# A change to a kernel

A Trainium2 kernel in Tile for eight cores. Each change is traced through the code before it is run; then its result is given, and at the end why.

## The inputs

From the reference program:

~~~python
D_MODEL = 1024
BATCH = 1
SEQ = 1024
DEPTH = 1
CHUNK = 64
LEFT_CHUNKS = 8
BAND = (LEFT_CHUNKS + 1) * CHUNK
HEAD_DIM = 64
A_HEADS = 8
A_WIDTH = A_HEADS * HEAD_DIM
REL_CLIP = 256
B_HEADS = 4
B_QK_WIDTH = B_HEADS * 2 * HEAD_DIM
B_V_WIDTH = B_HEADS * 2 * HEAD_DIM
ROPE_THETA = 500000.0
ROT_DIM = HEAD_DIM // 4
D_FF = 2816
Q_BLOCK = 128
EPS = 1e-6
NEG = -1e30
IN_SIZES = (A_WIDTH, A_WIDTH, A_WIDTH, B_QK_WIDTH, B_QK_WIDTH, B_V_WIDTH, D_MODEL, D_MODEL)
IN_WIDTH = sum(IN_SIZES)
IN_SPLITS = np.cumsum(IN_SIZES)[:-1].tolist()
kernel_name = 'hybrid_chunk_diff_macaron'
_first_inputs = setup_float32
_narrow_inputs = setup_float32
~~~

The reference program's inputs, by name, type and shape, before any split over the cores:

~~~text
x: bfloat16 [1, 1024, 1024]
g_ffn1: bfloat16 [1, 1024]
w_ffn1_gu: bfloat16 [1, 1024, 5632]
w_ffn1_down: bfloat16 [1, 2816, 1024]
g_mix: bfloat16 [1, 1024]
w_in: bfloat16 [1, 1024, 5120]
qn_a: bfloat16 [1, 64]
kn_a: bfloat16 [1, 64]
rel_bias: bfloat16 [1, 513, 8]
qn_b: bfloat16 [1, 64]
kn_b: bfloat16 [1, 64]
lambda_q1: bfloat16 [1, 64]
lambda_k1: bfloat16 [1, 64]
lambda_q2: bfloat16 [1, 64]
lambda_k2: bfloat16 [1, 64]
g_subln: bfloat16 [1, 128]
w_up_a: bfloat16 [1, 512, 1024]
w_up_b: bfloat16 [1, 512, 1024]
w_out: bfloat16 [1, 1024, 1024]
g_ffn2: bfloat16 [1, 1024]
w_ffn2_gu: bfloat16 [1, 1024, 5632]
w_ffn2_down: bfloat16 [1, 2816, 1024]
g_final: bfloat16 [1, 1024]
~~~

## The kernel

This version passes the check below.

~~~python
import math
from contextlib import ExitStack
import numpy as np
import concourse.bass as bass
from concourse import mybir
DT = mybir.dt
AF = mybir.ActivationFunctionType
ALU = mybir.AluOpType
AX = mybir.AxisListType
F32, F32R, BF16 = DT.float32, DT.float32r, DT.bfloat16
GROUPS = [list(range(8))]
ALL = ("core_a", "core_b", "hbm")
EPS = 1e-6
NEG = -1e30
D = 1024
FF = 352
MT = [(0, 128), (128, 128), (256, 96)]
def input_shard_spec():
    return {
        "w_ffn1_down": (None, ALL, None),
        "w_ffn2_down": (None, ALL, None),
        "rel_bias": (None, None, ALL),
    }
def _constants():
    ident = np.eye(128, dtype=np.float32)
    block = np.kron(np.eye(2, dtype=np.float32), np.ones((64, 64), np.float32))
    comb = np.tile(np.eye(64, dtype=np.float32), (2, 2))
    ones = np.ones((128, 128), np.float32)
    rot = np.zeros((128, 128), np.float32)
    for i in range(8):
        rot[64 + 8 + i, 64 + i] = -1.0
        rot[64 + i, 64 + 8 + i] = 1.0
    mats = np.concatenate([ident, block, comb, ones, rot], axis=1)
    pos = np.arange(1024, dtype=np.float32)
    inv = (np.float32(500000.0) ** (-np.arange(0, 16, 2, dtype=np.float32) / np.float32(16))).astype(np.float32)
    ang = pos[:, None] * inv[None, :]
    cos = np.ones((128, 1024), np.float32)
    sin = np.zeros((128, 1024), np.float32)
    for i in range(16):
        cos[64 + i] = np.cos(ang[:, i % 8])
        sin[64 + i] = np.sin(ang[:, i % 8])
    return mats, np.concatenate([cos, sin], axis=1)
def kernel(tc, ins, outs):
    nc = tc.nc
    with ExitStack() as es:
        _body(tc, nc, ins, outs[0], es)
def _body(tc, nc, ins, out, es):
    V, S, G, T, SP = nc.vector, nc.scalar, nc.gpsimd, nc.tensor, nc.sync
    pid = nc.partition_id()
    mats_np, cs_np = _constants()
    mats_d = nc.inline_tensor(mats_np, name="k_mats")
    cs_d = nc.inline_tensor(cs_np, name="k_cs")
    sb = es.enter_context(tc.sbuf_pool(name="sb", bufs=1))
    ps = es.enter_context(tc.psum_pool(name="ps", bufs=1))
    dr = es.enter_context(tc.tile_pool(name="dr", bufs=1, space=bass.MemoryType.DRAM))
    x_d = ins["x"][0]
    def ps_pair(name):
        return ps.tile([128, 1024], F32, name=name, tag="sc", bufs=2)
    def ps_acc(name):
        return ps.tile([128, 512], F32, name=name, tag="acc", bufs=2)
    def ps_tp(shape, dtype, name):
        return ps.tile(shape, dtype, name=name, tag="tp", bufs=2)
    mats = sb.tile([128, 5 * 128], F32, name="mats")
    SP.dma_start(out=mats[:], in_=mats_d[:, :])
    ident = mats[:, 0:128]
    comb = mats[:, 256:384]
    ones = mats[:, 384:512]
    identb = sb.tile([128, 128], BF16, name="identb")
    V.tensor_copy(identb[:], ident)
    xts = {}
    def load_x(t):
        xt = sb.tile([128, 1024], BF16, name="xt", tag="xt", bufs=4)
        SP.dma_start(out=xt[:], in_=x_d[t * 128 : (t + 1) * 128, :])
        xts[t] = xt
    def col(src, n, name):
        b = sb.tile([128, n], BF16, name=name + "_b")
        SP.dma_start(out=b[:], in_=src.rearrange("(k p) -> p k", p=128))
        f = sb.tile([128, n], F32, name=name)
        V.tensor_copy(f[:], b[:])
        return f
    g1 = col(ins["g_ffn1"][0], 8, "g1")
    for t in range(4):
        load_x(t)
    wgu1 = sb.tile([128, 8, 2 * FF], F32R, name="wgu1", tag="slot1")
    def gu_cols(w, k, half):
        return w[0][k * 128 : (k + 1) * 128, bass.ds(pid * FF + half * 8 * FF, FF)]
    for k in range(8):
        st = sb.tile([128, 2, FF], BF16, name="stg", tag="stg", bufs=3)
        for half in range(2):
            SP.dma_start(out=st[:, half, :], in_=gu_cols(ins["w_ffn1_gu"], k, half))
        V.tensor_scalar(
            wgu1[:, k, :], st[:].rearrange("p a b -> p (a b)"), g1[:, k : k + 1], None, ALU.mult
        )
    for t in range(4, 8):
        load_x(t)
    wdn1 = sb.tile([128, 3, 1024], F32R, name="wdn1", tag="slot2")
    for m, (o, n) in enumerate(MT):
        st = sb.tile([128, 1024], BF16, name="stgd", tag="stg", bufs=3)
        SP.dma_start(out=st[:n, :], in_=ins["w_ffn1_down"][0][o : o + n, :])
        G.tensor_copy(wdn1[:n, m, :], st[:n, :])
    xo = sb.tile([128, 2, 512], BF16, name="xo")
    xv = x_d.rearrange("(c t r q) (h d) -> c t r q h d", c=2, t=4, r=8, h=2)
    for c in range(2):
        for h in range(2):
            for t in range(4):
                p0 = h * 64 + t * 16
                SP.dma_start(
                    out=xo[p0 : p0 + 16, c, :],
                    in_=x_d[bass.ds(pid * 16 + (c * 512 + t * 128), 16), h * 512 : (h + 1) * 512],
                )
    w_in = ins["w_in"][0]
    wq = sb.tile([128, 8, 256], F32R, name="wq", tag="slot3")
    wv = sb.tile([128, 8, 192], BF16, name="wv")
    pv = pid // 2
    segs = [
        (0, pid * 64, 64),
        (64, pid * 64 + 1536, 64),
        (128, pid * 64 + 512, 64),
        (192, pid * 64 + 2048, 64),
        (256, pid * 64 + 1024, 64),
        (320, pv * 128 + 2560, 128),
    ]
    for k2 in range(4):
        st = sb.tile([128, 2, 448], BF16, name="stgq", tag="stg", bufs=3)
        for d0, start, n in segs:
            SP.dma_start(
                out=st[:, :, d0 : d0 + n],
                in_=w_in[k2 * 256 : (k2 + 1) * 256, bass.ds(start, n)].rearrange("(k p) n -> p k n", p=128),
            )
        G.tensor_copy(wq[:, 2 * k2 : 2 * k2 + 2, :], st[:, :, 0:256])
        V.tensor_copy(wv[:, 2 * k2 : 2 * k2 + 2, :], st[:, :, 256:448])
    cs = sb.tile([128, 2, 1024], F32, name="cs", tag="slot4")
    SP.dma_start(out=cs[:].rearrange("p a b -> p (a b)"), in_=cs_d[:, :])
    blockr = sb.tile([128, 128], F32R, name="blockr")
    V.tensor_copy(blockr[:], mats[:, 128:256])
    rotr = sb.tile([128, 128], F32R, name="rotr")
    V.tensor_copy(rotr[:], mats[:, 512:640])
    def gain2(a, b, name, mul):
        t = sb.tile([128, 1], BF16, name=name + "_b")
        SP.dma_start(out=t[0:64, :], in_=a.rearrange("(p o) -> p o", o=1))
        SP.dma_start(out=t[64:128, :], in_=b.rearrange("(p o) -> p o", o=1))
        f = sb.tile([128, 1], F32, name=name)
        V.tensor_scalar(f[:], t[:], float(mul), None, ALU.mult)
        return f
    gq = gain2(ins["qn_a"][0], ins["qn_b"][0], "gq", 1.0)
    gk = gain2(ins["kn_a"][0], ins["kn_b"][0], "gk", 8.0)
    gmix = col(ins["g_mix"][0], 8, "gmix")
    gffn2 = col(ins["g_ffn2"][0], 8, "gffn2")
    gsub_b = sb.tile([128, 1], BF16, name="gsub_b")
    SP.dma_start(out=gsub_b[:], in_=ins["g_subln"][0].rearrange("(p o) -> p o", o=1))
    gsub = sb.tile([128, 1], F32, name="gsub")
    V.tensor_scalar(gsub[:], gsub_b[:], 0.8 * math.sqrt(128.0), None, ALU.mult)
    gfin = sb.tile([128, 512], BF16, name="gfin")
    for h in range(2):
        SP.dma_start(
            out=gfin[h * 64 : (h + 1) * 64, :],
            in_=ins["g_final"][:, h * 512 : (h + 1) * 512].to_broadcast([64, 512]),
        )
    V.tensor_scalar(gfin[:], gfin[:], 32.0, None, ALU.mult)
    lam4 = sb.tile([64, 4, 64], BF16, name="lam4")
    for i, n in enumerate(("lambda_q1", "lambda_k1", "lambda_q2", "lambda_k2")):
        SP.dma_start(out=lam4[:, i, :], in_=ins[n][:, :].to_broadcast([64, 64]))
    lpr = sb.tile([64, 2, 64], F32, name="lpr")
    V.tensor_tensor(lpr[:], lam4[:, 0::2, :], lam4[:, 1::2, :], ALU.mult)
    lsum = sb.tile([64, 2], F32, name="lsum")
    V.tensor_reduce(lsum[:], lpr[:], AX.X, ALU.add)
    lexp = sb.tile([64, 2], F32, name="lexp")
    S.activation(lexp[:], lsum[:], AF.Exp)
    neglam = sb.tile([64, 1], F32, name="neglam")
    V.tensor_tensor(neglam[:], lexp[:, 1:2], lexp[:, 0:1], ALU.subtract)
    V.tensor_scalar(neglam[:], neglam[:], 0.2, None, ALU.subtract)
    erev = dr.tile([1, 768], BF16, name="erev")
    rb = sb.tile([1, 513], BF16, name="rb", tag="ost", bufs=3)
    SP.dma_start(out=rb[:], in_=ins["rel_bias"][0].rearrange("a b -> b a"))
    er = sb.tile([1, 768], BF16, name="er", tag="biasb")
    V.tensor_copy(er[:, 0:384], rb[:, 129:513])
    V.tensor_copy(er[:, 384:768], rb[:, 512:513].to_broadcast([1, 384]))
    SP.dma_start(out=erev[:, :], in_=er[:])
    biasb = sb.tile([128, 640], BF16, name="biasb", tag="biasb")
    e0 = erev[:, 0:768]
    SP.dma_start(out=biasb[:], in_=bass.AP(e0.tensor, e0.offset, [[1, 128], [1, 640]]))
    bias = sb.tile([128, 640], F32, name="bias")
    bv = biasb[:, :]
    V.tensor_copy(bias[:], bass.AP(bv.tensor, bv.offset + 639, [list(bv.ap[0]), [-1, 640]]))
    V.memset(bias[0:64, 576:640], NEG)
    V.memset(bias[64:128, 0:64], NEG)
    half = sb.tile([128, 4], F32, name="half")
    V.memset(half[:], -0.5)
    eps64 = sb.tile([128, 1], F32, name="eps64")
    V.memset(eps64[:], 64 * EPS)
    def rstd(out_ap, ss_ap, n):
        V.tensor_scalar(out_ap, ss_ap, n * EPS, None, ALU.add)
        G.tensor_tensor(out_ap, out_ap, half[: out_ap.shape[0], : out_ap.shape[1]], ALU.pow)
    def ffn1_prep(c):
        xT = sb.tile([128, 8, 512], F32R, name="xT", tag="big16", bufs=2)
        rbc = sb.tile([128, 512], F32, name="rbc", tag="rt", bufs=2)
        pr = ps_acc("pr")
        for t in range(4):
            xt = xts[4 * c + t]
            pt = ps_tp([128, 8, 128], BF16, "pt")
            for k in range(8):
                T.transpose(pt[:, k, :], xt[:, k * 128 : (k + 1) * 128], identb[:])
            dst = xT[:, :, t * 128 : (t + 1) * 128]
            if t % 2 == 0:
                V.tensor_copy(dst, pt[:])
            else:
                S.activation(dst, pt[:], AF.Copy)
        for t in range(4):
            xt = xts[4 * c + t]
            junk = sb.tile([128, 1024], BF16, name="junk", tag="junk")
            ss = sb.tile([128, 1], F32, name="ss", tag="ss", bufs=2)
            S.activation(junk[:], xt[:], AF.Square, accum_out=ss[:])
            rstd(ss[:], ss[:], D)
            dg = sb.tile([128, 128], F32, name="dg", tag="dg", bufs=2)
            V.tensor_scalar(dg[:], ident, ss[:], 32.0, ALU.mult, ALU.mult)
            T.matmul(pr[:, t * 128 : (t + 1) * 128], lhsT=ones, rhs=dg[:], start=True, stop=True)
        V.tensor_copy(rbc[:], pr[:])
        return xT, rbc
    def gate_up(wgu, rhs, outv, dtype, rbc):
        mids = []
        for m, (o, n) in enumerate(MT):
            pp = ps_pair("pgu")
            for k in range(8):
                for half in range(2):
                    T.matmul(
                        outv(pp[:n, half * 512 : (half + 1) * 512]),
                        lhsT=wgu[:, k, half * FF + o : half * FF + o + n],
                        rhs=rhs(k),
                        start=(k == 0),
                        stop=(k == 7),
                    )
            th = sb.tile([128, 512], F32, name="th", tag="th", bufs=2)
            if rbc is not None:
                gp = sb.tile([128, 512], F32, name="gp", tag="gp", bufs=2)
                V.tensor_tensor(gp[:n], pp[:n, 0:512], rbc[:n], ALU.mult)
                gs = gp[:n]
            else:
                gs = pp[:n, 0:512]
            us = pp[:n, 512:1024]
            S.activation(th[:n], gs, AF.Tanh, scale=0.5)
            V.scalar_tensor_tensor(th[:n], th[:n], 1.0, gs, ALU.add, ALU.mult)
            if rbc is not None:
                G.tensor_tensor(th[:n], th[:n], rbc[:n], ALU.mult)
            mid = sb.tile([128, 512], dtype, name="mid", tag="mid", bufs=5)
            V.tensor_tensor(mid[:n], th[:n], us, ALU.mult)
            mids.append(mid)
        return mids
    def down_rs(wdn, mid, dtype, own):
        for h in range(2):
            part = sb.tile([128, 4, 512], dtype, name="part", tag="part", bufs=2)
            for t in range(4):
                pd = ps_acc("pd")
                for m, (o, n) in enumerate(MT):
                    T.matmul(
                        pd[:],
                        lhsT=mid[m][:n, t * 128 : (t + 1) * 128],
                        rhs=wdn[:n, m, h * 512 : (h + 1) * 512],
                        start=(m == 0),
                        stop=(m == 2),
                    )
                if t % 2 == 0:
                    S.activation(part[:, t, :], pd[:], AF.Copy)
                else:
                    V.tensor_copy(part[:, t, :], pd[:])
            dst = own[h * 64 : (h + 1) * 64, :]
            with tc.collective(
                replica_groups=GROUPS, shared_outs=[dst], shared_ins=[part[:]], sems=1
            ) as cc:
                (s,) = cc.sems
                inc = cc.remote_dma_broadcast_einops(
                    dst, part[:], remote_sem=s, reduce="R (S q) t d -> S (t q) d", op=ALU.add
                )
                cc.wait_inc(s, inc, acquire=[dst], acquire_for_writing=[part[:]])
    def all_gather(dst, src):
        with tc.collective(replica_groups=GROUPS, shared_outs=[dst], sems=1) as cc:
            (s,) = cc.sems
            inc = cc.remote_dma_broadcast_einops(dst, src, remote_sem=s, repeat="R p f -> S p R f")
            cc.wait_inc(s, inc, acquire=[dst])
    def own_rstd(xa):
        junk = sb.tile([128, 512], BF16, name="junk2", tag="junk")
        ss = sb.tile([128, 1], F32, name="ss2", tag="ss", bufs=2)
        S.activation(junk[:], xa, AF.Square, accum_out=ss[:])
        pc = ps_tp([128, 1], F32, "pc")
        T.matmul(pc[:], lhsT=comb, rhs=ss[:], start=True, stop=True)
        r = sb.tile([128, 1], F32, name="rr", tag="rr", bufs=2)
        rstd(r[:], pc[:], D)
        return r
    def norm_T(xa, gain, outs_):
        r = own_rstd(xa)
        hn = sb.tile([128, 512], F32, name="hn", tag="hn")
        V.tensor_scalar(hn[:], xa, r[:], 32.0, ALU.mult, ALU.mult)
        pt = ps_tp([128, 4, 128], F32, "pth")
        for j in range(4):
            T.transpose(pt[:, j, :], hn[:, j * 128 : (j + 1) * 128], ident)
        for o in outs_:
            for h in range(2):
                V.tensor_tensor(
                    o[:, h * 4 : (h + 1) * 4, :],
                    pt[:, :, h * 64 : (h + 1) * 64],
                    gain[:, h * 4 : (h + 1) * 4].unsqueeze(2).to_broadcast([128, 4, 64]),
                    ALU.mult,
                )
    x1 = [sb.tile([128, 512], F32, name=f"x1_{c}") for c in range(2)]
    own, x2 = x1, x1
    h2b = sb.tile([128, 8, 128], BF16, name="h2b")
    hall = [None, None]
    flat = lambda a: a
    def ffn1_gu(c, prep):
        xT, rbc = prep
        return gate_up(wgu1, lambda k: xT[:, k, :], flat, F32R, rbc)
    def own1(c):
        V.scalar_tensor_tensor(x1[c][:], own[c][:], 0.25, xo[:, c, :], ALU.mult, ALU.add)
        h2 = sb.tile([128, 8, 64], F32R, name="h2", tag="h2")
        norm_T(x1[c][:], gmix, [h2, h2b[:, :, c * 64 : (c + 1) * 64]])
        hall[c] = sb.tile([128, 8, 512], F32R, name="hall", tag="big16", bufs=2)
        all_gather(hall[c][:], h2[:].rearrange("p k j -> p (k j)"))
    T1 = [sb.tile([128, 512], F32R, name=f"T1_{c}", tag="rt", bufs=2) for c in range(2)]
    T2 = sb.tile([128, 1024], F32R, name="T2")
    vt = sb.tile([128, 8, 192], BF16, name="vt")
    def hview(hl, k):
        return hl[:, :, k * 64 : (k + 1) * 64].rearrange("p r (t q) -> p t r q", t=4)
    def hout(a):
        return a.rearrange("p (t r q) -> p t r q", t=4, r=8)
    def qkv(c):
        hl = hall[c]
        cosv = cs[:, 0, c * 512 : (c + 1) * 512]
        sinv = cs[:, 1, c * 512 : (c + 1) * 512]
        for i, (gain, dst) in enumerate(((gq, T1[c][:]), (gk, T2[:, c * 512 : (c + 1) * 512]))):
            pq = ps_acc("pq")
            for k in range(8):
                T.matmul(
                    hout(pq[:]), lhsT=wq[:, k, i * 128 : (i + 1) * 128], rhs=hview(hl, k), start=(k == 0), stop=(k == 7)
                )
            sq = sb.tile([128, 512], F32R, name="sq", tag="th", bufs=2)
            S.activation(sq[:], pq[:], AF.Square)
            pss = ps_tp([128, 512], F32, "pss")
            T.matmul(pss[:], lhsT=blockr[:], rhs=sq[:], start=True, stop=True)
            rs = sb.tile([128, 512], F32, name="rs", tag="gp", bufs=2)
            S.activation(rs[:], pss[:], AF.Ln, bias=eps64[:])
            S.activation(rs[:], rs[:], AF.Exp, scale=-0.5)
            qn = sb.tile([128, 512], F32R, name="qn", tag="qn")
            V.scalar_tensor_tensor(qn[:], pq[:], gain[:], rs[:], ALU.mult, ALU.mult)
            prt = ps_tp([128, 512], F32, "prt")
            T.matmul(prt[:], lhsT=rotr[:], rhs=qn[:], start=True, stop=True)
            qc = sb.tile([128, 512], F32, name="qc", tag="th", bufs=2)
            V.tensor_tensor(qc[:], qn[:], cosv, ALU.mult)
            rsn = sb.tile([128, 512], F32, name="rsn", tag="gp", bufs=2)
            V.tensor_tensor(rsn[:], prt[:], sinv, ALU.mult)
            V.tensor_tensor(dst, qc[:], rsn[:], ALU.add)
        hv = sb.tile([128, 8, 512], BF16, name="hv", tag="part", bufs=2)
        for k in range(8):
            G.tensor_copy(hout(hv[:, k, :]), hview(hl, k))
        for t in range(4):
            pvv = ps_tp([128, 192], F32, "pvv")
            for k in range(8):
                T.matmul(
                    pvv[:],
                    lhsT=hv[:, k, t * 128 : (t + 1) * 128],
                    rhs=wv[:, k, :],
                    start=(k == 0),
                    stop=(k == 7),
                )
            S.activation(vt[:, c * 4 + t, :], pvv[:], AF.Copy)
    rc = [None, None]
    def attention(c):
        ost = sb.tile([128, 4, 192], BF16, name="ost", tag="ost", bufs=3)
        for bl in range(4):
            b = 4 * c + bl
            for typ in range(2):
                k0 = max(0, b - 4) if typ == 0 else 0
                n = b - k0 + 1
                W = n * 128
                rows = slice(0, 64) if typ == 0 else slice(64, 128)
                psc = ps_pair("psc")
                for j in range(0, W, 512):
                    w = min(512, W - j)
                    T.matmul(
                        psc[:, j : j + w],
                        lhsT=T1[c][rows, bl * 128 : (bl + 1) * 128],
                        rhs=T2[rows, k0 * 128 + j : k0 * 128 + j + w],
                        start=True,
                        stop=True,
                    )
                nmx = sb.tile([128, 1], F32, name="nmx", tag="nmx", bufs=4)
                rsum = sb.tile([128, 1], F32, name="rsum", tag="rsum", bufs=4)
                p = sb.tile([128, 1024], BF16, name="p", tag="xt", bufs=4)
                if typ == 0:
                    sA = sb.tile([128, 640], F32, name="sA", tag="sA")
                    V.tensor_tensor(sA[:, :W], psc[:, :W], bias[:, 640 - W :], ALU.add)
                    V.tensor_reduce(nmx[:], sA[:, :W], AX.X, ALU.max, negate=True)
                    src = sA
                else:
                    V.memset(psc[0:64, W - 64 : W], NEG)
                    V.tensor_reduce(nmx[:], psc[:, :W], AX.X, ALU.max, negate=True)
                    src = psc
                S.activation(p[:, :W], src[:, :W], AF.Exp, bias=nmx[:], accum_out=rsum[:])
                ppt = ps_tp([128, 8, 128], BF16, "ppt")
                for j in range(n):
                    T.transpose(ppt[:, j, :], p[:, j * 128 : (j + 1) * 128], identb[:])
                pT = sb.tile([128, 8, 128], BF16, name="pT", tag="xt", bufs=4)
                if typ == 0:
                    V.tensor_copy(pT[:, :n, :], ppt[:, :n, :])
                else:
                    S.activation(pT[:, :n, :], ppt[:, :n, :], AF.Copy)
                dv = slice(0, 64) if typ == 0 else slice(64, 192)
                nv = dv.stop - dv.start
                po = ps_acc("po")
                for j in range(n):
                    T.matmul(
                        po[:, :nv], lhsT=pT[:, j, :], rhs=vt[:, k0 + j, dv], start=(j == 0), stop=(j == n - 1)
                    )
                rin = sb.tile([128, 1], F32, name="rin", tag="rin", bufs=4)
                V.reciprocal(rin[:], rsum[:])
                V.tensor_scalar(ost[:, bl, dv], po[:, :nv], rin[:], None, ALU.mult)
        rc[c] = sb.tile([64, 8, 192], BF16, name="rc", tag="stg", bufs=3)
        with tc.collective(replica_groups=GROUPS, shared_outs=[rc[c][:]], sems=1) as cc:
            (s,) = cc.sems
            inc = cc.remote_dma_broadcast_einops(
                rc[c][:], ost[:], remote_sem=s, rearrange="R (S q) t d -> S (t q) R d"
            )
            cc.wait_inc(s, inc, acquire=[rc[c][:]])
    wup = sb.tile([128, 8, 1024], BF16, name="wup", tag="slot1")
    wout = sb.tile([128, 8, 1024], BF16, name="wout", tag="slot2")
    hall3 = [None, None]
    def load_late():
        SP.dma_start(out=wup[:, 0:4, :], in_=ins["w_up_a"][0].rearrange("(k p) n -> p k n", p=128))
        SP.dma_start(out=wup[:, 4:8, :], in_=ins["w_up_b"][0].rearrange("(k p) n -> p k n", p=128))
        SP.dma_start(out=wout[:], in_=ins["w_out"][0].rearrange("(k p) n -> p k n", p=128))
    tg = sb.tile([128, 16, 128], DT.float16, name="tg")
    wgs = []
    def load_gate(i):
        w = sb.tile([128, 8, 256], BF16, name="wg", tag="wg", bufs=2)
        SP.dma_start(
            out=w[:], in_=w_in[:, 3072 + i * 256 : 3072 + (i + 1) * 256].rearrange("(k p) n -> p k n", p=128)
        )
        wgs.append(w)
    def gates(i):
        w = wgs[i]
        pg = ps_acc("pg")
        for m in range(2):
            for k in range(8):
                T.matmul(
                    pg[:, m * 128 : (m + 1) * 128],
                    lhsT=w[:, k, m * 128 : (m + 1) * 128],
                    rhs=h2b[:, k, :],
                    start=(k == 0),
                    stop=(k == 7),
                )
        S.activation(tg[:, 2 * i : 2 * i + 2, :].rearrange("p a b -> p (a b)"), pg[:, 0:256], AF.Tanh, scale=0.5)
    def mix(c):
        r_ = rc[c]
        ob = sb.tile([64, 4, 128], F32, name="ob", tag="hn")
        V.scalar_tensor_tensor(ob[:], r_[:, 1::2, 64:192], neglam[:], r_[:, 0::2, 64:192], ALU.mult, ALU.add)
        sq = sb.tile([64, 4, 128], F32, name="obsq", tag="th", bufs=2)
        S.activation(sq[:], ob[:], AF.Square)
        ss = sb.tile([64, 4], F32, name="obss", tag="ss", bufs=2)
        V.tensor_reduce(ss[:], sq[:], AX.X, ALU.add)
        rstd(ss[:], ss[:], 128)
        obn = sb.tile([64, 4, 128], BF16, name="obn", tag="junk")
        V.tensor_tensor(obn[:], ob[:], ss[:].unsqueeze(2).to_broadcast([64, 4, 128]), ALU.mult)
        oac = sb.tile([64, 8, 64], BF16, name="oac", tag="oac")
        G.tensor_copy(oac[:], r_[:, :, 0:64])
        pt = ps_tp([128, 8, 64], BF16, "pto")
        for j in range(4):
            T.transpose(
                pt[:, j, :],
                oac[:].rearrange("p a b -> p (a b)")[:, j * 128 : (j + 1) * 128],
                identb[0:64, 0:64],
            )
            T.transpose(pt[:, 4 + j, :], obn[:, j, :], identb[0:64, 0:64])
        oT = sb.tile([128, 8, 64], BF16, name="oT", tag="oT")
        V.tensor_copy(oT[:, 0:4, :], pt[:, 0:4, :])
        V.tensor_scalar(oT[:, 4:8, :], pt[:, 4:8, :], gsub[:], None, ALU.mult)
        pu = ps_pair("pu")
        for ab in range(2):
            for m in range(8):
                o = ab * 512 + m * 64
                for k in range(4):
                    T.matmul(
                        pu[:, o : o + 64],
                        lhsT=wup[:, ab * 4 + k, m * 128 : (m + 1) * 128],
                        rhs=oT[:, ab * 4 + k, :],
                        start=(k == 0),
                        stop=(k == 3),
                    )
        yy = [sb.tile([128, 512], F32, name="yy", tag="gp", bufs=2) for _ in range(2)]
        for ab in range(2):
            V.scalar_tensor_tensor(
                yy[ab][:].rearrange("p (m j) -> p m j", j=64),
                tg[:, ab * 8 : (ab + 1) * 8, c * 64 : (c + 1) * 64],
                1.0,
                pu[:, ab * 512 : (ab + 1) * 512].rearrange("p (m j) -> p m j", j=64),
                ALU.add,
                ALU.mult,
            )
        y = sb.tile([128, 8, 64], BF16, name="y", tag="y")
        V.tensor_tensor(y[:].rearrange("p a b -> p (a b)"), yy[0][:], yy[1][:], ALU.add)
        px = ps_acc("px")
        for k in range(8):
            for h in range(2):
                T.matmul(
                    px[h * 64 : (h + 1) * 64, :],
                    lhsT=y[:, k, :],
                    rhs=wout[:, k, h * 512 : (h + 1) * 512],
                    start=(k == 0),
                    stop=(k == 7),
                )
        V.scalar_tensor_tensor(x2[c][:], px[:], 0.5, x1[c][:], ALU.mult, ALU.add)
        h3 = sb.tile([128, 8, 64], BF16, name="h3", tag="ost", bufs=3)
        norm_T(x2[c][:], gffn2, [h3])
        hall3[c] = sb.tile([128, 8, 512], BF16, name="hall3", tag="big16", bufs=2)
        all_gather(hall3[c][:], h3[:].rearrange("p k j -> p (k j)"))
    wgu2 = sb.tile([128, 8, 2 * FF], BF16, name="wgu2", tag="slot3")
    wdn2 = sb.tile([128, 3, 1024], BF16, name="wdn2", tag="slot4")
    def load_ffn2():
        for half in range(2):
            SP.dma_start(
                out=wgu2[:, :, half * FF : (half + 1) * FF],
                in_=ins["w_ffn2_gu"][0][:, bass.ds(pid * FF + half * 8 * FF, FF)].rearrange("(k p) n -> p k n", p=128),
            )
        for m, (o, n) in enumerate(MT):
            SP.dma_start(out=wdn2[:n, m, :], in_=ins["w_ffn2_down"][0][o : o + n, :])
    def ffn2(c):
        hl = hall3[c]
        mid = gate_up(wgu2, lambda k: hview(hl, k), hout, BF16, None)
        down_rs(wdn2, mid, BF16, ownb[c])
    ownb = [sb.tile([128, 512], BF16, name=f"ownb{c}") for c in range(2)]
    def final(c):
        x3 = sb.tile([128, 512], F32, name="x3", tag="hn")
        V.scalar_tensor_tensor(x3[:], ownb[c][:], 0.25, x2[c][:], ALU.mult, ALU.add)
        r = own_rstd(x3[:])
        o = sb.tile([128, 512], BF16, name="o", tag="ost", bufs=3)
        V.scalar_tensor_tensor(o[:], x3[:], r[:], gfin[:], ALU.mult, ALU.mult)
        fin = sb.tile([128, 8, 512], BF16, name="fin", tag="big16", bufs=2)
        all_gather(fin[:], o[:])
        ov = out[0]
        for h in range(2):
            for t in range(4):
                p0 = h * 64 + t * 16
                r0 = c * 512 + t * 128
                SP.dma_start(
                    out=ov[r0 : r0 + 128, h * 512 : (h + 1) * 512].rearrange("(r q) d -> q r d", q=16),
                    in_=fin[p0 : p0 + 16, :, :],
                )
    prep0 = ffn1_prep(0)
    mid0 = ffn1_gu(0, prep0)
    prep1 = ffn1_prep(1)
    down_rs(wdn1, mid0, F32, own[0])
    mid1 = ffn1_gu(1, prep1)
    for i in range(2):
        load_gate(i)
    own1(0)
    down_rs(wdn1, mid1, F32, own[1])
    load_late()
    qkv(0)
    own1(1)
    attention(0)
    qkv(1)
    load_ffn2()
    attention(1)
    for i in range(8):
        gates(i)
        if i + 2 < 8:
            load_gate(i + 2)
    mix(0)
    mix(1)
    ffn2(0)
    final(0)
    ffn2(1)
    final(1)
~~~

## The check

Each version is built for the chip and then run in the instruction-level simulator with its race detector on. The run must end, and the outputs must be finite and agree with the reference within bounds. A version can fail by a data race, a semaphore race, a deadlock, NaN or inf, wrong values, a read of memory that it has not written, or a refusal by the build. The simulator fills memory that was never written with NaN and refuses most reads of bytes that still belong to an earlier tile. Tile gives a tile its slot at its first write; tiles of one tag take their slots in the order in which the code first writes them, while other ready work may be reordered; a deadlock over slots is found when the kernel is built.

## Change 1, to the kernel above

~~~diff
--- before.py
+++ after.py
@@ -1,5 +1,6 @@
 import math
 from contextlib import ExitStack
+import ml_dtypes
 import numpy as np
 import concourse.bass as bass
 from concourse import mybir
@@ -34,12 +35,9 @@
     pos = np.arange(1024, dtype=np.float32)
     inv = (np.float32(500000.0) ** (-np.arange(0, 16, 2, dtype=np.float32) / np.float32(16))).astype(np.float32)
     ang = pos[:, None] * inv[None, :]
-    cos = np.ones((128, 1024), np.float32)
-    sin = np.zeros((128, 1024), np.float32)
-    for i in range(16):
-        cos[64 + i] = np.cos(ang[:, i % 8])
-        sin[64 + i] = np.sin(ang[:, i % 8])
-    return mats, np.concatenate([cos, sin], axis=1)
+    cos = np.tile(np.cos(ang).T, (2, 1))
+    sin = np.tile(np.sin(ang).T, (2, 1))
+    return mats, np.concatenate([cos, sin], axis=1).astype(np.float32)
 def kernel(tc, ins, outs):
     nc = tc.nc
     with ExitStack() as es:
@@ -48,6 +46,7 @@
     V, S, G, T, SP = nc.vector, nc.scalar, nc.gpsimd, nc.tensor, nc.sync
     pid = nc.partition_id()
     mats_np, cs_np = _constants()
+    ident_d = nc.inline_tensor(np.eye(128).astype(ml_dtypes.bfloat16), name="k_ident")
     mats_d = nc.inline_tensor(mats_np, name="k_mats")
     cs_d = nc.inline_tensor(cs_np, name="k_cs")
     sb = es.enter_context(tc.sbuf_pool(name="sb", bufs=1))
@@ -60,36 +59,47 @@
         return ps.tile([128, 512], F32, name=name, tag="acc", bufs=2)
     def ps_tp(shape, dtype, name):
         return ps.tile(shape, dtype, name=name, tag="tp", bufs=2)
+    identb = sb.tile([128, 128], BF16, name="identb")
+    SP.dma_start(out=identb[:], in_=ident_d[:, :])
+    xts = {}
+    def load_x(t):
+        xt = sb.tile([128, 1024], BF16, name="xt", tag="xt", bufs=4)
+        SP.dma_start(out=xt[:], in_=x_d[t * 128 : (t + 1) * 128, :])
+        xts[t] = xt
+    def col(src, n, name, eng):
+        b = sb.tile([128, n], BF16, name=name + "_b")
+        eng.dma_start(out=b[:], in_=src.rearrange("(k p) -> p k", p=128))
+        f = sb.tile([128, n], F32, name=name)
+        V.tensor_copy(f[:], b[:])
+        return f
+    load_x(0)
+    g1 = col(ins["g_ffn1"][0], 8, "g1", S)
+    wgu1 = sb.tile([128, 8, 2 * FF], F32R, name="wgu1", tag="slot1")
+    gu_v = ins["w_ffn1_gu"][0].rearrange("k (h f) -> k h f", h=2)
+    stw = [sb.tile([128, 4, 2, FF], BF16, name="stw", tag="part", bufs=2) for _ in range(2)]
+    def load_gu(k):
+        S.dma_start(
+            out=stw[k // 4][:, k % 4, :, :], in_=gu_v[k * 128 : (k + 1) * 128, :, bass.ds(pid * FF, FF)]
+        )
+    for t in range(1, 4):
+        load_gu(2 * (t - 1))
+        load_gu(2 * (t - 1) + 1)
+        load_x(t)
+    load_gu(6)
+    load_gu(7)
     mats = sb.tile([128, 5 * 128], F32, name="mats")
     SP.dma_start(out=mats[:], in_=mats_d[:, :])
     ident = mats[:, 0:128]
     comb = mats[:, 256:384]
     ones = mats[:, 384:512]
-    identb = sb.tile([128, 128], BF16, name="identb")
-    V.tensor_copy(identb[:], ident)
-    xts = {}
-    def load_x(t):
-        xt = sb.tile([128, 1024], BF16, name="xt", tag="xt", bufs=4)
-        SP.dma_start(out=xt[:], in_=x_d[t * 128 : (t + 1) * 128, :])
-        xts[t] = xt
-    def col(src, n, name):
-        b = sb.tile([128, n], BF16, name=name + "_b")
-        SP.dma_start(out=b[:], in_=src.rearrange("(k p) -> p k", p=128))
-        f = sb.tile([128, n], F32, name=name)
-        V.tensor_copy(f[:], b[:])
-        return f
-    g1 = col(ins["g_ffn1"][0], 8, "g1")
-    for t in range(4):
-        load_x(t)
-    wgu1 = sb.tile([128, 8, 2 * FF], F32R, name="wgu1", tag="slot1")
-    def gu_cols(w, k, half):
-        return w[0][k * 128 : (k + 1) * 128, bass.ds(pid * FF + half * 8 * FF, FF)]
     for k in range(8):
-        st = sb.tile([128, 2, FF], BF16, name="stg", tag="stg", bufs=3)
-        for half in range(2):
-            SP.dma_start(out=st[:, half, :], in_=gu_cols(ins["w_ffn1_gu"], k, half))
-        V.tensor_scalar(
-            wgu1[:, k, :], st[:].rearrange("p a b -> p (a b)"), g1[:, k : k + 1], None, ALU.mult
+        eng = G if k in (3, 6) else V
+        eng.tensor_scalar(
+            wgu1[:, k, :],
+            stw[k // 4][:, k % 4, :, :].rearrange("p a b -> p (a b)"),
+            g1[:, k : k + 1],
+            None,
+            ALU.mult,
         )
     for t in range(4, 8):
         load_x(t)
@@ -98,16 +108,6 @@
         st = sb.tile([128, 1024], BF16, name="stgd", tag="stg", bufs=3)
         SP.dma_start(out=st[:n, :], in_=ins["w_ffn1_down"][0][o : o + n, :])
         G.tensor_copy(wdn1[:n, m, :], st[:n, :])
-    xo = sb.tile([128, 2, 512], BF16, name="xo")
-    xv = x_d.rearrange("(c t r q) (h d) -> c t r q h d", c=2, t=4, r=8, h=2)
-    for c in range(2):
-        for h in range(2):
-            for t in range(4):
-                p0 = h * 64 + t * 16
-                SP.dma_start(
-                    out=xo[p0 : p0 + 16, c, :],
-                    in_=x_d[bass.ds(pid * 16 + (c * 512 + t * 128), 16), h * 512 : (h + 1) * 512],
-                )
     w_in = ins["w_in"][0]
     wq = sb.tile([128, 8, 256], F32R, name="wq", tag="slot3")
     wv = sb.tile([128, 8, 192], BF16, name="wv")
@@ -120,21 +120,34 @@
         (256, pid * 64 + 1024, 64),
         (320, pv * 128 + 2560, 128),
     ]
-    for k2 in range(4):
-        st = sb.tile([128, 2, 448], BF16, name="stgq", tag="stg", bufs=3)
+    for k4 in range(2):
+        st = sb.tile([128, 4, 448], BF16, name="stgq", tag="wg", bufs=2)
         for d0, start, n in segs:
             SP.dma_start(
                 out=st[:, :, d0 : d0 + n],
-                in_=w_in[k2 * 256 : (k2 + 1) * 256, bass.ds(start, n)].rearrange("(k p) n -> p k n", p=128),
+                in_=w_in[k4 * 512 : (k4 + 1) * 512, bass.ds(start, n)].rearrange("(k p) n -> p k n", p=128),
             )
-        G.tensor_copy(wq[:, 2 * k2 : 2 * k2 + 2, :], st[:, :, 0:256])
-        V.tensor_copy(wv[:, 2 * k2 : 2 * k2 + 2, :], st[:, :, 256:448])
+        G.tensor_copy(wq[:, 4 * k4 : 4 * k4 + 4, :], st[:, :, 0:256])
+        G.tensor_copy(wv[:, 4 * k4 : 4 * k4 + 4, :], st[:, :, 256:448])
     cs = sb.tile([128, 2, 1024], F32, name="cs", tag="slot4")
-    SP.dma_start(out=cs[:].rearrange("p a b -> p (a b)"), in_=cs_d[:, :])
+    G.memset(cs[:, 0, :], 1.0)
+    G.memset(cs[:, 1, :], 0.0)
+    SP.dma_start(out=cs[64:80, :, :].rearrange("p a b -> p (a b)"), in_=cs_d[:, :])
     blockr = sb.tile([128, 128], F32R, name="blockr")
-    V.tensor_copy(blockr[:], mats[:, 128:256])
+    G.tensor_copy(blockr[:], mats[:, 128:256])
     rotr = sb.tile([128, 128], F32R, name="rotr")
-    V.tensor_copy(rotr[:], mats[:, 512:640])
+    G.tensor_copy(rotr[:], mats[:, 512:640])
+    identr = sb.tile([128, 128], F32R, name="identr")
+    G.tensor_copy(identr[:], mats[:, 0:128])
+    xo = sb.tile([128, 2, 512], BF16, name="xo")
+    for c in range(2):
+        for h in range(2):
+            for t in range(4):
+                p0 = h * 64 + t * 16
+                SP.dma_start(
+                    out=xo[p0 : p0 + 16, c, :],
+                    in_=x_d[bass.ds(pid * 16 + (c * 512 + t * 128), 16), h * 512 : (h + 1) * 512],
+                )
     def gain2(a, b, name, mul):
         t = sb.tile([128, 1], BF16, name=name + "_b")
         SP.dma_start(out=t[0:64, :], in_=a.rearrange("(p o) -> p o", o=1))
@@ -144,8 +157,8 @@
         return f
     gq = gain2(ins["qn_a"][0], ins["qn_b"][0], "gq", 1.0)
     gk = gain2(ins["kn_a"][0], ins["kn_b"][0], "gk", 8.0)
-    gmix = col(ins["g_mix"][0], 8, "gmix")
-    gffn2 = col(ins["g_ffn2"][0], 8, "gffn2")
+    gmix = col(ins["g_mix"][0], 8, "gmix", SP)
+    gffn2 = col(ins["g_ffn2"][0], 8, "gffn2", SP)
     gsub_b = sb.tile([128, 1], BF16, name="gsub_b")
     SP.dma_start(out=gsub_b[:], in_=ins["g_subln"][0].rearrange("(p o) -> p o", o=1))
     gsub = sb.tile([128, 1], F32, name="gsub")
@@ -216,19 +229,27 @@
             T.matmul(pr[:, t * 128 : (t + 1) * 128], lhsT=ones, rhs=dg[:], start=True, stop=True)
         V.tensor_copy(rbc[:], pr[:])
         return xT, rbc
-    def gate_up(wgu, rhs, outv, dtype, rbc):
-        mids = []
+    def gate_up(wgu, rhs, outv, dtype, rbc, lead=1):
+        mids, pps = [], {}
+        def mms(ms):
+            for m in ms:
+                pps[m] = ps_pair("pgu")
+            for k in range(8):
+                for m in ms:
+                    o, n = MT[m]
+                    for half in range(2):
+                        T.matmul(
+                            outv(pps[m][:n, half * 512 : (half + 1) * 512]),
+                            lhsT=wgu[:, k, half * FF + o : half * FF + o + n],
+                            rhs=rhs(k),
+                            start=(k == 0),
+                            stop=(k == 7),
+                        )
+        mms(range(lead))
         for m, (o, n) in enumerate(MT):
-            pp = ps_pair("pgu")
-            for k in range(8):
-                for half in range(2):
-                    T.matmul(
-                        outv(pp[:n, half * 512 : (half + 1) * 512]),
-                        lhsT=wgu[:, k, half * FF + o : half * FF + o + n],
-                        rhs=rhs(k),
-                        start=(k == 0),
-                        stop=(k == 7),
-                    )
+            if m >= lead:
+                mms([m])
+            pp = pps[m]
             th = sb.tile([128, 512], F32, name="th", tag="th", bufs=2)
             if rbc is not None:
                 gp = sb.tile([128, 512], F32, name="gp", tag="gp", bufs=2)
@@ -245,7 +266,8 @@
             V.tensor_tensor(mid[:n], th[:n], us, ALU.mult)
             mids.append(mid)
         return mids
-    def down_rs(wdn, mid, dtype, own):
+    def down_send(wdn, mid, dtype, rv):
+        parts = []
         for h in range(2):
             part = sb.tile([128, 4, 512], dtype, name="part", tag="part", bufs=2)
             for t in range(4):
@@ -262,15 +284,19 @@
                     S.activation(part[:, t, :], pd[:], AF.Copy)
                 else:
                     V.tensor_copy(part[:, t, :], pd[:])
-            dst = own[h * 64 : (h + 1) * 64, :]
-            with tc.collective(
-                replica_groups=GROUPS, shared_outs=[dst], shared_ins=[part[:]], sems=1
-            ) as cc:
-                (s,) = cc.sems
+            parts.append(part)
+        with tc.collective(replica_groups=GROUPS, shared_outs=[rv[:]], sems=2) as cc:
+            for h in range(2):
+                dst = rv[h * 64 : (h + 1) * 64, :, :]
                 inc = cc.remote_dma_broadcast_einops(
-                    dst, part[:], remote_sem=s, reduce="R (S q) t d -> S (t q) d", op=ALU.add
-                )
-                cc.wait_inc(s, inc, acquire=[dst], acquire_for_writing=[part[:]])
+                    dst, parts[h][:], remote_sem=cc.sems[h], rearrange="R (S q) t d -> S (t q) R d"
+                )
+                cc.wait_inc(cc.sems[h], inc, acquire=[dst])
+    def part_sum(rv, idt):
+        pa = ps_acc("psum")
+        for r in range(8):
+            T.matmul(pa[:], lhsT=idt, rhs=rv[:, r, :], start=(r == 0), stop=(r == 7))
+        return pa
     def all_gather(dst, src):
         with tc.collective(replica_groups=GROUPS, shared_outs=[dst], sems=1) as cc:
             (s,) = cc.sems
@@ -301,15 +327,21 @@
                     ALU.mult,
                 )
     x1 = [sb.tile([128, 512], F32, name=f"x1_{c}") for c in range(2)]
-    own, x2 = x1, x1
+    x2 = x1
+    rv1, rv2 = [None, None], [None, None]
     h2b = sb.tile([128, 8, 128], BF16, name="h2b")
     hall = [None, None]
     flat = lambda a: a
     def ffn1_gu(c, prep):
         xT, rbc = prep
-        return gate_up(wgu1, lambda k: xT[:, k, :], flat, F32R, rbc)
+        mid = gate_up(wgu1, lambda k: xT[:, k, :], flat, F32R, rbc, lead=2 - c)
+        return mid
+    def ffn1_down(c, mid):
+        rv1[c] = sb.tile([128, 8, 512], F32R, name="rv1", tag="big16", bufs=2)
+        down_send(wdn1, mid, F32R, rv1[c])
     def own1(c):
-        V.scalar_tensor_tensor(x1[c][:], own[c][:], 0.25, xo[:, c, :], ALU.mult, ALU.add)
+        pa = part_sum(rv1[c], identr[:])
+        V.scalar_tensor_tensor(x1[c][:], pa[:], 0.25, xo[:, c, :], ALU.mult, ALU.add)
         h2 = sb.tile([128, 8, 64], F32R, name="h2", tag="h2")
         norm_T(x1[c][:], gmix, [h2, h2b[:, :, c * 64 : (c + 1) * 64]])
         hall[c] = sb.tile([128, 8, 512], F32R, name="hall", tag="big16", bufs=2)
@@ -385,15 +417,16 @@
                 rsum = sb.tile([128, 1], F32, name="rsum", tag="rsum", bufs=4)
                 p = sb.tile([128, 1024], BF16, name="p", tag="xt", bufs=4)
                 if typ == 0:
-                    sA = sb.tile([128, 640], F32, name="sA", tag="sA")
-                    V.tensor_tensor(sA[:, :W], psc[:, :W], bias[:, 640 - W :], ALU.add)
-                    V.tensor_reduce(nmx[:], sA[:, :W], AX.X, ALU.max, negate=True)
-                    src = sA
+                    sA = sb.tile([128, 640], F32, name="sA", tag="sA", bufs=2)
+                    V.tensor_tensor_reduce(
+                        sA[:, :W], psc[:, :W], bias[:, 640 - W :], -1.0, 3e38, ALU.add, ALU.min, nmx[:]
+                    )
+                    src, sgn = sA, -1.0
                 else:
                     V.memset(psc[0:64, W - 64 : W], NEG)
                     V.tensor_reduce(nmx[:], psc[:, :W], AX.X, ALU.max, negate=True)
-                    src = psc
-                S.activation(p[:, :W], src[:, :W], AF.Exp, bias=nmx[:], accum_out=rsum[:])
+                    src, sgn = psc, 1.0
+                S.activation(p[:, :W], src[:, :W], AF.Exp, bias=nmx[:], scale=sgn, accum_out=rsum[:])
                 ppt = ps_tp([128, 8, 128], BF16, "ppt")
                 for j in range(n):
                     T.transpose(ppt[:, j, :], p[:, j * 128 : (j + 1) * 128], identb[:])
@@ -523,11 +556,12 @@
     def ffn2(c):
         hl = hall3[c]
         mid = gate_up(wgu2, lambda k: hview(hl, k), hout, BF16, None)
-        down_rs(wdn2, mid, BF16, ownb[c])
-    ownb = [sb.tile([128, 512], BF16, name=f"ownb{c}") for c in range(2)]
+        rv2[c] = sb.tile([128, 8, 512], BF16, name="rv2", tag="part", bufs=2)
+        down_send(wdn2, mid, BF16, rv2[c])
     def final(c):
         x3 = sb.tile([128, 512], F32, name="x3", tag="hn")
-        V.scalar_tensor_tensor(x3[:], ownb[c][:], 0.25, x2[c][:], ALU.mult, ALU.add)
+        pa = part_sum(rv2[c], identb[:])
+        V.scalar_tensor_tensor(x3[:], pa[:], 0.25, x2[c][:], ALU.mult, ALU.add)
         r = own_rstd(x3[:])
         o = sb.tile([128, 512], BF16, name="o", tag="ost", bufs=3)
         V.scalar_tensor_tensor(o[:], x3[:], r[:], gfin[:], ALU.mult, ALU.mult)
@@ -545,16 +579,16 @@
     prep0 = ffn1_prep(0)
     mid0 = ffn1_gu(0, prep0)
     prep1 = ffn1_prep(1)
-    down_rs(wdn1, mid0, F32, own[0])
+    ffn1_down(0, mid0)
     mid1 = ffn1_gu(1, prep1)
-    for i in range(2):
-        load_gate(i)
     own1(0)
-    down_rs(wdn1, mid1, F32, own[1])
-    load_late()
+    ffn1_down(1, mid1)
+    load_gate(0)
+    load_gate(1)
     qkv(0)
     own1(1)
     attention(0)
+    load_late()
     qkv(1)
     load_ffn2()
     attention(1)
~~~

### Trace

1. Hunks in order.
- `ml_dtypes` import; `_constants` returns a 16-row cos/sin table; new `ident_d`, so `identb` is loaded by DMA.
- `load_gu` stages `w_ffn1_gu` in two `stw` tiles, tag `part` (bufs 2), from the ACT queue; `eng` G or V scales into `wgu1`. `mats` loads later.
- `xo` moves; `stgq` becomes [128,4,448], tag `wg`; `cs` gets memsets plus a DMA to rows 64:80; G casts; new `identr`.
- `gate_up` gains `lead`, holding two `sc` PSUM tiles.
- `down_rs` becomes `down_send` plus `part_sum`: two `part` tiles, one collective, `sems=2`, receive buffer `rv`, and a matmul sum in tag `acc`.
- `rv1` takes tag `big16`; `rv2` takes tag `part`; `ownb` goes.
- `sA` gets bufs 2 and `tensor_tensor_reduce`; the Exp gets `scale=sgn`.
- The tail moves `load_gate` and `load_late`.

2. Tables. `ang` is [1024,8], so `np.tile(np.cos(ang).T, (2, 1))` is [16,1024] with row i holding frequency i % 8, as the old loop had. The concatenation is [16,2048] and fills `cs[64:80]`. The other rows get 1.0 and 0.0 from the G memsets over all 128 partitions. The memsets and the DMA overlap on rows 64:80, but they are accesses of one tile, which Tile orders as WAW. Values are unchanged.

3. First-stage weights. `stw[0]` is 4·2·352·2 = 5632 bytes and fits the 8192-byte `part` slot. k = 0..3 go to `stw[0]` and k = 4..7 to `stw[1]`. For k = 0, `gu_v` gives columns h·2816 + pid·352, equal to the old `pid * FF + half * 8 * FF`. k = 7 reads rows 896:1024 into `stw[1]` index 3. Every piece is written before its scale reads it. G touches only SBUF here. The next `part` tiles need `stw` released, which happens after the eight scales, and those wait on nothing later.

4. `stgq`: two trips, k4 = 0 rows 0:512 and k4 = 1 rows 512:1024. It is 3584 bytes against `wg` at 4096. The six segments cover 0..448 exactly. `load_gate(0)` takes the first slot again after the G copies. Closed.

5. PSUM: `sc` is 2 × 4 KiB, `acc` 2 × 2 KiB and `tp` 2 × 2 KiB, together 16 KiB. With `lead=2`, m = 0 and m = 1 fill both `sc` slots, interleaving over k but in different banks, so no group clears another's bits. m = 2 waits for m = 0's V reads, issued before `mms([2])`. In `part_sum`, r = 0 starts and r = 7 stops on one bank. Both operands are F32R for `rv1` and BF16 for `rv2`.

6. Softmax: `sA` = -(psc + bias) and `nmx` = min over it = -max, if the operands mean scale, seed, op0, op1 in that order. Then Exp(-1·sA + nmx) is exp(s - max). Only `psc` is in PSUM, within the rule the Trainium skill's PSUM page states of at most one PSUM tensor input on VectorE.

7. SBUF space. Growth is `identr` 512 + second `sA` 2560 - `ownb` 2048 = 1024 bytes. Total in bytes:
- mats 2560, identb 256, xt 8192, slot1 22528, slot2 16384, stg 9216: 59136.
- xo 2048, slot3 11264, wv 3072, slot4 8192, blockr and rotr 1024: 84736.
- gfin 1024, lam4 512, lpr 512, ost 4608, biasb 1536, bias 2560: 95488.
- big16 32768, rt 4096, junk 2048, dg 1024, th 4096, gp 4096: 143616.
- mid 10240, part 16384, hn 2048, x1 4096, h2 2048, h2b 2048: 180480.
- T2 4096, vt 3072, qn 2048, one sA 2560, tg 4096, wg 8192: 204544.
- oac, oT, y 3072; second sA 2560; identr 512: 210688.
Small tiles, at 32 bytes padded, add about 1056, giving 211744 against 212992 (the skill's SBUF page puts about 208 KiB usable). By this count it fits.

8. Tag `big16`, two slots, first writes in order: xT0, xT1, rv1[0], hall[0], rv1[1], hall[1], hall3[0], hall3[1], fin, fin. rv1[0] can take the slot of xT0, done with `mid0`. hall[0] can take that of xT1, done with `mid1`, which precedes `own1(0)`. rv1[1] can take that of rv1[0], read by `part_sum` in `own1(0)`. hall[1] can take that of hall[0], read by `qkv(0)` before `own1(1)`. No cycle here.

9. Tag `part`, two slots. `ffn1_down(0)` writes part h=0 and part h=1 into both slots, then its collective sends them into `rv1`, which is `big16`; they release after the send. `ffn1_down(1)` likewise. Then hv, hv. Could the second `down_send` caller differ? `ffn2` has `rv2[c] = sb.tile([128, 8, 512], BF16, name="rv2", tag="part", bufs=2)`, then `down_send(wdn2, mid, BF16, rv2[c])`. Inside, the h loop writes `part` h=0 and h=1, tag `part`, bufs 2, and `parts.append(part)` keeps both for the collective that follows.
- First writes for c = 0: part h=0 (slot A), part h=1 (slot B), then `rv2[0]`, whose first writer is the `remote_dma_broadcast_einops` into `dst = rv[h * 64 : (h + 1) * 64, :, :]`.
- `rv2[0]` needs A or B. A is released when part h=0's last reader ends, and that reader is `parts[0][:]` in the same broadcast that writes `rv2[0]`. B is the same with h=1.
- The send waits for the slot and the slot waits for the send: a cycle.

10. Could another order escape it? If `rv2[0]` held a slot from its `tile()` line, parts h=0 and h=1 would share the one left. Part h=1 would wait for part h=0's read, which is in the collective after the loop. Sending h=0 first would need the collective to start before part h=1 exists, while `part_sum` cannot release `rv2[0]` before both halves arrive. Here both parts are first written before `rv2[0]`, and three tiles live at once in two slots is a cycle. The old code escaped because `ownb` had its own storage.

11. Remaining place: `down_send` drops `shared_ins` and `acquire_for_writing=[part[:]]`. The wait counts arrivals at this core, not completion of its own sends, so reuse of a `part` slot by the next `part` or hv could race. How the builder tracks the source is not printed, so this stays open. It would be met only at run time.

12. Weighing. The `part` cycle at `ffn2(0)` is certain on every schedule and is found when the kernel is built, ahead of any race from step 11. No operand refusal was found in steps 3 to 7. The forecast is a deadlock over the slots of tag `part`.

Verdict before the run: it deadlocks (chance of passing: 4 in 100).

### Result

The version deadlocked.

~~~text
concourse.bass_interp.DeadlockException: Deadlock detected!
Tile rv2_1845 (needed by I-1888, InstRemoteDMABroadcastHostgenTriggerAnt from kernel.py::288) is waiting for a slot of tag 'part' of pool 'sb' (bufs=2); all of that tag's slots are held by part_1846, part_1867.
If the tiles on a line above must be live at the same time, raise bufs= for their tag or give some of them another tag.
Core 0, ins I-1890, InstRemoteDMABroadcastHostgenTriggerAnt from kernel.py::291 deadlocked waiting for instruction I-1888, InstRemoteDMABroadcastHostgenTriggerAnt from kernel.py::288 to complete in instruction I-1890
Core 0, ins I-1891, InstRemoteWaitInc from kernel.py::294 deadlocked waiting for instruction I-1890, InstRemoteDMABroadcastHostgenTriggerAnt from kernel.py::291 to complete in instruction I-1891
Core 0, ins I-1891, InstRemoteWaitInc from kernel.py::294 deadlocked waiting for instruction I-1888, InstRemoteDMABroadcastHostgenTriggerAnt from kernel.py::288 to complete in instruction I-1891
Core 0, ins I-1892, InstRemoteDMABroadcastHostgenTriggerAnt from kernel.py::291 deadlocked waiting for instruction I-1888, InstRemoteDMABroadcastHostgenTriggerAnt from kernel.py::288 to complete in instruction I-1892
Core 0, ins I-1892, InstRemoteDMABroadcastHostgenTriggerAnt from kernel.py::291 deadlocked waiting for instruction I-1891, InstRemoteWaitInc from kernel.py::294 to start in instruction I-1892
Core 0, ins I-1893, InstRemoteWaitInc from kernel.py::294 deadlocked waiting for instruction I-1892, InstRemoteDMABroadcastHostgenTriggerAnt from kernel.py::291 to complete in instruction I-1893
Core 0, ins I-1893, InstRemoteWaitInc from kernel.py::294 deadlocked waiting for instruction I-1888, InstRemoteDMABroadcastHostgenTriggerAnt from kernel.py::288 to complete in instruction I-1893
Core 0, ins I-1896, InstMatmult from kernel.py::298 deadlocked waiting for instruction I-1891, InstRemoteWaitInc from kernel.py::294 to complete in instruction I-1896
[cut]
~~~

## Trying a fix

Step 9 found this cycle: `rv2_1845` waits for tag `part` (bufs=2), held by `part_1846` and `part_1867`, whose sends stand behind I-1888. `rv2` needs a slot elsewhere. A third `part` slot, 8192 bytes, exceeds step 7's remainder; `big16` has room. `rv1` already sits there.

~~~diff
--- before.py
+++ after.py
@@ -557,5 +557,5 @@
         hl = hall3[c]
         mid = gate_up(wgu2, lambda k: hview(hl, k), hout, BF16, None)
-        rv2[c] = sb.tile([128, 8, 512], BF16, name="rv2", tag="part", bufs=2)
+        rv2[c] = sb.tile([128, 8, 512], BF16, name="rv2", tag="big16", bufs=2)
         down_send(wdn2, mid, BF16, rv2[c])
     def final(c):
~~~

`rv2[0]` takes the slot of `hall3[0]` after `gate_up`, `fin` the slot that `part_sum` frees, and `rv2[1]` that of `hall3[1]` or the first `fin`, so no wait points backwards. The 8192 bytes fit a 16384-byte slot and the space total stays. The remaining risks are the reuse of `part` after the sends, the operand order of `tensor_tensor_reduce` and the tight SBUF count; each looks small. Chance of passing: 86 in 100.

The patched version passed the check.

The run confirms that the slot cycle is gone and that no second fault follows under the check; the patched version was not run on a chip. The patch cures the fault and keeps the change whole. It adds waits: `rv2[0]` can be announced to the peers only once `gate_up` has read `hall3[0]`, and `rv2[1]` waits for `hall3[1]` or the first `fin`.

## Why change 1 failed

The rule is Tile's slot rule, as the message prints it: tiles that must be live together need as many slots of their tag. In `ffn2` the receive buffer must have its slot before either send can start, and each `part` is held until its send has read it.

Before the change `ownb` had storage of its own, and each pass over `h` in `down_rs` ended with its own collective, so no destination competed with the two parts.

On a chip. The build stops while the instructions are being ordered, so no program exists and nothing reaches a chip.

The trace in hindsight. The forecast was right. Steps 9 and 10 decided it: two live parts and `rv2` in two slots.

Step 9 is off in one point: "whose first writer is the `remote_dma_broadcast_einops`". The message has the slot needed by I-1888, at line 288, while the broadcasts are at line 291. I-1888 is likely the ready signal of the `with tc.collective(` statement, three lines above the broadcast, and both broadcasts wait behind it. The cycle is the same.

Step 6 rested on a guessed operand order, and the patched version keeps those lines, which supports it. Step 11's doubt also stays in the patched version, which still has no `acquire_for_writing`. With `rearrange=` each core pushes its own part, so no peer pulls from it as under `reduce=`, and the simulator reported no race. The byte sums recount correctly.

To carry over. When a collective's receive buffer shares a pool tag with its send tiles, count the tiles that must be live together at the collective against `bufs`: sources that only the collective can free, plus the destination it needs first.
